# A change to a kernel

A Trainium2 kernel in raw Bass. Each change is traced through the code before it is run; then its result is given, and at the end why.

## The inputs

From the reference program:

~~~python
D_MODEL = 1024
BATCH = 1
SEQ = 512
DEPTH = 1
N_META = 16
EPS = 1e-6
NEG = -1e30
M_HEADS = 8
M_DQK = 64
M_DV = 128
M_CHUNK = 64
A_HEADS = 8
A_NOPE = 128
A_ROPE = 64
A_DV = 128
Q_LORA = 256
KV_LORA = 128
ROPE_THETA = 10000.0
Q_BLOCK = 128
N_EXPERTS = 32
TOP_K = 4
D_FF = 1024
SWIGLU_ALPHA = 1.702
SWIGLU_LIMIT = 7.0
MOE_BLOCK = 128
IN_SIZES = (M_HEADS * M_DQK, M_HEADS * M_DQK, M_HEADS * M_DV, M_HEADS * M_DV,
            2 * M_HEADS, 2 * M_HEADS, Q_LORA, KV_LORA, A_ROPE, 2 * D_MODEL)
D_IN = sum(IN_SIZES)
IN_OFFSETS = tuple(int(s) for s in np.cumsum(IN_SIZES)[:-1])
kernel_name = 'hybrid_mlstm_mla_moe_encoder'
_drawn_inputs = setup_inputs
def setup_inputs(seed: int = 0) -> dict:
    key = jax.random.key(seed)
    ks = jax.random.split(key, 22)
    f32 = jnp.float32
    def nrm(k, shape, scale):
        return jax.random.normal(k, shape, f32) * scale
    def gain(k, shape):
        return 1.0 + 0.02 * jax.random.normal(k, shape, f32)
    f_bias = jnp.linspace(3.0, 6.0, M_HEADS, dtype=f32)[None, None, :]
    return {
        'x': nrm(ks[0], (BATCH, SEQ, D_MODEL), 1.0),
        'meta_tokens': nrm(ks[1], (N_META, D_MODEL), 1.0),
        'norm_mix': gain(ks[2], (DEPTH, D_MODEL)),
        'w_in': nrm(ks[3], (DEPTH, D_MODEL, D_IN), D_MODEL ** -0.5),
        'm_b_i': nrm(ks[4], (DEPTH, 2, M_HEADS), 0.1),
        'm_b_f': f_bias + nrm(ks[5], (DEPTH, 2, M_HEADS), 0.1),
        'm_norm': gain(ks[6], (DEPTH, M_HEADS, M_DV)),
        'w_m_proj': nrm(ks[7], (DEPTH, M_HEADS * M_DV, D_MODEL), (M_HEADS * M_DV) ** -0.5),
        'a_w_uq': nrm(ks[8], (DEPTH, Q_LORA, A_HEADS, A_NOPE + A_ROPE), Q_LORA ** -0.5),
        'a_w_ukv': nrm(ks[9], (DEPTH, KV_LORA, A_HEADS, A_NOPE + A_DV), KV_LORA ** -0.5),
        'a_norm_q': gain(ks[10], (DEPTH, Q_LORA)),
        'a_norm_kv': gain(ks[11], (DEPTH, KV_LORA)),
        'w_a_proj': nrm(ks[12], (DEPTH, A_HEADS * A_DV, D_MODEL), (A_HEADS * A_DV) ** -0.5),
        'w_out': nrm(ks[13], (DEPTH, D_MODEL, D_MODEL), D_MODEL ** -0.5),
        'norm_ffn': gain(ks[14], (DEPTH, D_MODEL)),
        'w_router': nrm(ks[15], (DEPTH, D_MODEL, N_EXPERTS), D_MODEL ** -0.5),
        'b_router': nrm(ks[16], (DEPTH, N_EXPERTS), 0.01),
        'w1': nrm(ks[17], (DEPTH, N_EXPERTS, D_MODEL, 2 * D_FF), D_MODEL ** -0.5),
        'b1': nrm(ks[18], (DEPTH, N_EXPERTS, 2 * D_FF), 0.01),
        'w2': nrm(ks[19], (DEPTH, N_EXPERTS, D_FF, D_MODEL), D_FF ** -0.5),
        'b2': nrm(ks[20], (DEPTH, N_EXPERTS, D_MODEL), 0.01),
        'norm_final': gain(ks[21], (D_MODEL,)),
    }
def setup_inputs(seed=0):
    import zlib
    import numpy as np
    out = dict(_drawn_inputs(seed))
    spreads = {}
    factors = {'m_b_i': 22.425,
     'a_norm_q': 5.521,
     'a_norm_kv': 4.253,
     'b1': 21.918,
     'b2': 25.136,
     'norm_final': 7.527,
     'm_norm': 6.429,
     'norm_ffn': 2.782,
     'b_router': 3.472}
    for name, (base, spread) in spreads.items():
        noise = np.random.default_rng([zlib.crc32(name.encode()), seed]).standard_normal(out[name].shape)
        drawn = base * np.exp(spread * noise) if base else spread * noise
        out[name] = __import__('jax').numpy.asarray(drawn.astype(out[name].dtype))
    for name, factor in factors.items():
        out[name] = (out[name] * factor).astype(out[name].dtype)
    return out
~~~

## The kernel

This version passes the check below. Parts that the changes do not touch are left out, as marked.

~~~python
import numpy as np
from contextlib import ExitStack
import concourse.bass as bass
from concourse import mybir
F32 = mybir.dt.float32
BF16 = mybir.dt.bfloat16
I32 = mybir.dt.int32
ALU = mybir.AluOpType
ACT = mybir.ActivationFunctionType
AX = mybir.AxisListType
P = 128
D = 1024
KT = D // P
T = 512
META = 16
MT = T // P
TK = T + META
H = 8
PAIRS = H // 2
DQK, DV = 64, 128
NOPE, ROPE, ADV = 128, 64, 128
# ... lines 22 to 34 left out
TT = CAP // 32
QR = D // 4
NQ = 18
OVW = 24
# ... lines 39 to 42 left out
LAST_P = (E - 2) // PERIOD
PIECES = {0: 2, 1: 1, 2: 2}
SPARE = CAP
# ... lines 46 to 52 stand in the diff
    c = np.zeros((P, K_END), np.float32)
    s, t = np.arange(P)[:, None], np.arange(P)[None, :]
    c[:, K_ID:K_ID + P] = s == t
# ... lines 56 to 84 left out
    for h0 in (0, ROPE):
# ... lines 86 to 109 left out
class Steps:
    def __init__(self, eng, sem, start=0, per=None):
        self.eng, self.sem, self.start, self.per, self.n = eng, sem, start, per, 0
    def did(self, ins):
        ins.then_inc(self.sem, 1)
        self.n += 1
    def settle(self):
        self.eng.wait_ge(self.sem, self.start + self.n)
    def alone(self, ins):
        self.did(ins)
        self.settle()
# ... lines 121 to 130 left out
def build(ctx, nc, x, meta, norm_mix, w_in, m_b_i, m_b_f, m_norm, w_m_proj, w_uq, w_ukv, a_norm_q,
# ... lines 132 to 135 left out
    def sem(name):
        return ctx.enter_context(nc.semaphore(name))
    def dram(name, shape, dt):
        return nc.dram_tensor(name, shape, dt, kind="Internal").ap()
    def view(t, at, *dims):
        n = 1
        for d in dims:
            n *= d
        v = t[:, at:at + n]
        if len(dims) == 2:
            v = v.rearrange("p (a b) -> p a b", a=dims[0])
        elif len(dims) == 3:
            v = v.rearrange("p (a b c) -> p a b c", a=dims[0], b=dims[1])
        return v
    ct = sb("ct", K_END)
    ident, ones = ct[:, K_ID:K_ID + P], ct[:, K_ONE:K_ONE + P]
    mask_f, mask_b = ct[:, K_MF:K_MF + P], ct[:, K_MB:K_MB + P]
    before = ct[:, K_US:K_US + P]
# ... lines 154 to 158 left out
    ring = sb("ring", SLOTS * SLOT)
# ... lines 160 to 165 left out
    mix_sb = sb("mix_sb", KT * T)
# ... lines 167 to 173 left out
    def col(*dims):
        n = 1
        for d in dims:
            n *= d
        at_small[0] += n
        assert at_small[0] <= 1800, at_small
        return view(small, at_small[0] - n, *dims)
    g_mix = col(KT)
    g_q, g_kv = col(2), col(1)
    g_m = col(H)
# ... lines 184 to 193 stand in the diff
    hss, hrs = col(2, MT), col(2, MT)
    neg_max, row_sum, row_inv = col(8), col(8), col(8)
# ... lines 196 to 201 stand in the diff
    pe_ut, un_ready, rstd_ready, ut_ready = map(sem, ("pe_ut", "un_ready", "rstd_ready", "ut_ready"))
    sumsq_x = sem("sumsq_x")
    pad_ready, ones_ready = sem("pad_ready"), sem("ones_ready")
    half_bc = half_col.broadcast_to([P, MT])
    junk2 = view(at_sb, 0, T)
    u_meta = view(at_sb, 3 * D, KT, 32)
    KA = 280
# ... lines 209 to 218 stand in the diff
    pv_used, hss_ready, hrs_ready, h_ready, t_used = map(sem, ("pv_used", "hss_ready", "hrs_ready", "h_ready", "t_used"))
    at_w = sem("at_w")
    pe_aq, pe_ak, pe_av, pe_av2 = map(sem, ("pe_aq", "pe_ak", "pe_av", "pe_av2"))
    aq_ready, ar_ready, ak_ready, av_ready = map(sem, ("aq_ready", "ar_ready", "ak_ready", "av_ready"))
    pe_sc, max_ready, exp_ready, p_ready, pe_pt, ptx_ready, ptm_ready, pe_ao, ao_ready = map(
        sem, ("pe_sc", "max_ready", "exp_ready", "p_ready", "pe_pt", "ptx_ready", "ptm_ready", "pe_ao", "ao_ready"))
    gx_w = [sem(f"gx_w{n}") for n in range(4)]
    pe_g, gexp_ready, sig_ready, mix_ready = map(sem, ("pe_g", "gexp_ready", "sig_ready", "mix_ready"))
    wo_in, pe_h, h_out = map(sem, ("wo_in", "pe_h", "h_out"))
# ... lines 228 to 256 left out
    gains_in, wr_in, b1f_in, b1_ready, b1_selected, xt_ready, xt_stored, pe_xt, xtT_ready, pe_lg = map(sem, (
        "gains_in", "wr_in", "b1f_in", "b1_ready", "b1_selected", "xt_ready", "xt_stored", "pe_xt", "xtT_ready", "pe_lg"))
    ex_in, ex_ready, sel_ready, pe_pos, pos_used, xtT0_ready, wrg_ready, rows_ready, table_ready, spare_in, placed, tab_in, idx4_ready = map(sem, (
        "ex_in", "ex_ready", "sel_ready", "pe_pos", "pos_used", "xtT0_ready", "wrg_ready", "rows_ready", "table_ready", "spare_in", "placed", "tab_in", "idx4_ready"))
    g_all_ready, pe_gT, gT_ready, pe_b2, sum_added = map(sem, ("g_all_ready", "pe_gT", "gT_ready", "pe_b2", "sum_added"))
    chunk_in = [sem(f"chunk_in{c}") for c in range(SLOTS)]
    xg_in, y_out = [[sem(f"{name}{n}") for n in range(2)] for name in ("xg_in", "y_out")]
    idx_ready, xgT_ready, w1_used, w2_used, pe_hid, hid_used = map(sem, (
        "idx_ready", "xgT_ready", "w1_used", "w2_used", "pe_hid", "hid_used"))
    g_ready, s_ready, act_ready, actT_ready, pe_y, y_ready = map(sem, (
# ... lines 267 to 279 left out
    token_in, mine_ready, pe_last, last_added = map(sem, ("token_in", "mine_ready", "pe_last", "last_added"))
    out_ready, out_stored = sem("out_ready"), sem("out_stored")
    def slot(n):
        return n * SLOT
# ... lines 284 to 290 left out
    root = view(ring, slot(7), SLOT)
    zif, g_tmp, lf_hi = (view(mix_sb, (2 + n) * TK, TK) for n in range(3))
# ... lines 293 to 315 stand in the diff
    w_kv = view(ring, slot(0) + 1024, 2 * (NOPE + ADV))
    qn = view(ring, slot(1), 2, T)
# ... lines 318 to 328 left out
    xt_dram = dram("xt_dram", [T * 4, QR], F32)
# ... lines 330 to 384 left out
    def bank(b):
        return PS[:, b, :]
# ... lines 387 to 394 left out
    def passed(eng):
        eng.sem_inc(waits_passed, 1)
# ... lines 397 to 401 left out
    def _(sp):
        def load_x(m):
            dst, src = (xs[:, m, :], x[m * P:(m + 1) * P, :]) if m < MT else (meta_sb[0:META, :], meta)
            sp.dma_start(dst, src).then_inc(x_tile_in[m], 16)
# ... lines 406 to 412 left out
        sp.dma_start(w_misc[:, :, 0:C_CKV - C_IF], win[:, :, C_IF:C_CKV]).then_inc(misc_in, 16)
        sp.dma_start(rope_k, c_rope_k).then_inc(rope_in, 16)
# ... lines 415 to 421 stand in the diff
                sp.wait_ge(pe_v, i)
            sp.dma_start(wv_s, win[:, :, bass.ds(i * (2 * DV) + C_V, 2 * DV)]).then_inc(ml_w[1], 16)
            if again:
                sp.wait_ge(pe_o, i * 2)
            sp.dma_start(wo_s, win[:, :, bass.ds(i * (2 * DV) + C_O, 2 * DV)]).then_inc(ml_w[2], 16)
# ... lines 427 to 433 stand in the diff
            for k in range(2):
                for c, w0, w in ((0, 0, NOPE), (2 * NOPE, NOPE, ROPE)):
                    sp.dma_start(w_q[:, k, c:c + 2 * w].rearrange("p (h n) -> p h n", h=2),
                                 wuq[:, k, bass.ds(i * 2, 2), w0:w0 + w]).then_inc(at_w, 16)
            sp.dma_start(w_kv, wukv[:, bass.ds(i * (2 * (NOPE + ADV)), 2 * (NOPE + ADV))]).then_inc(at_w, 16)
# ... lines 439 to 445 stand in the diff
            load_gates(par, 0, win, C_G, par)
            load_gates(par, 1, wmp, 0, par)
        with sp.Fori(1, PAIRS) as i:
            load_at(i, True)
            for par in range(2):
                for n in range(2):
                    sp.wait_ge(pe_g, i * 4 + (2 * par + n - 3))
                    passed(sp)
                    load_gates(par, n, (win, wmp)[n], (C_G, 0)[n], i * 2 + par)
        for par in range(2):
            for n in range(2):
                sp.wait_ge(pe_g, 4 * PAIRS + 2 * par + n - 3)
                load_gates(par, n, (win, wap)[n], (C_G + D, 0)[n], par)
        sp.wait_ge(ao_ready, H + 1)
        sp.dma_start(w_o, wop).then_inc(wo_in, 16)
        with sp.Fori(1, KT // 2) as i:
            for par in range(2):
                for n in range(2):
                    sp.wait_ge(pe_g, i * 4 + (4 * PAIRS + 2 * par + n - 3))
# ... lines 465 to 467 left out
        sp.dma_start(gain_f, norm_ffn.partition_broadcast(P)).then_inc(gains_in, 16)
        sp.dma_start(gain_l, norm_final.partition_broadcast(P)).then_inc(gains_in, 16)
        def load_w1(c, e):
            sp.dma_start(w1_pair[c], w1v[:, bass.ds(e, 1), 2 * c:2 * c + 2, :].rearrange("p e k n -> p (e k n)")).then_inc(chunk_in[2 * c], 16)
        def load_w2(c, e, dst=w2_pair, sems=(8, 10)):
            sp.dma_start(dst[c], w2v[:, bass.ds(e, 1), 4 * c:4 * c + 4, :].rearrange("p e k n -> p (e k n)")).then_inc(chunk_in[sems[c]], 16)
# ... lines 474 to 480 left out
        def load_up(i, e):
            for c in range(2):
# ... lines 483 to 486 left out
                sp.dma_start(w1_half[c], w1v[:, bass.ds(e, 1), 4 * c:4 * c + 4, :].rearrange("p e k n -> p (e k n)")).then_inc(chunk_in[4 * c], 16)
# ... lines 488 to 543 left out
        with sp.If(over > 0):
# ... lines 545 to 548 left out
            with sp.Fori(0, over) as n:
                sp.wait_ge(y_out[0], n * 48 + PUTS)
                expert = sp.value_load(over_i[0:1, bass.ds(n, 1)], min_val=0, max_val=E - 1)
                first = sp.value_load(over_i[0:1, bass.ds(n + OVW, 1)], min_val=0, max_val=NQ - TT)
                for j in range(4):
                    sp.dma_start(tab_ov[32 * j:32 * j + 32], tab_by[bass.ds(expert, 1), bass.ds(first, TT), :, :].rearrange("e q p v -> p q (e v)")).then_inc(tabo_in, 16)
# ... lines 555 to 564 left out
    def _(pool):
        st = Steps(pool, pool_steps)
        with nc.allow_non_contiguous_dma(reason="small vectors turned to columns"):
# ... lines 568 to 571 left out
            for d in range(2):
                pool.dma_start(gate_bias[32 * d:32 * d + H, :], m_b_i[d].rearrange("(h a) -> h a", a=1)).then_inc(small_in, 16)
                pool.dma_start(gate_bias[64 + 32 * d:64 + 32 * d + H, :], m_b_f[d].rearrange("(h a) -> h a", a=1)).then_inc(small_in, 16)
# ... lines 575 to 585 left out
        st.did(nc.gpsimd.tensor_copy(w_by[:, :, :, 0:H], w_misc[:, :, 0:4 * H].rearrange(by, n=4)))
        st.did(nc.gpsimd.tensor_copy(w_by[:, :, :, H:H + 16], w_misc[:, :, C_KR - C_IF:C_G - C_IF].rearrange(by, n=4)))
        st.settle()
        pool.sem_inc(pad_ready, 1)
        st.alone(nc.gpsimd.memset(zeros, 0.0))
        def clear_plane(k):
            pool.dma_start(y_by[:, bass.ds(k, 1), :, :].rearrange("p k m n -> p (k m) n"),
                           zeros.unsqueeze(1).broadcast_to([P, MT, D])).then_inc(spare_zeroed, 16)
        pool.dma_start(acc_rows[T:T + SPARE, :], zeros[0:SPARE, :]).then_inc(spare_zeroed, 16)
        base = st.end()
        nc.gpsimd.memset(v_sb[:, 0:MT, :, DV:DV + 1], 1.0).then_inc(ones_ready, 1)
# ... lines 597 to 616 stand in the diff
        base += 2 * PAIRS
        base_p = base
        st = Steps(pool, pool_steps, base_p)
        pool.dma_start(pair.rearrange("p m k v -> p (m k v)"), c_pair).then_inc(wr_in, 16)
        pool.dma_start(w_r, w_router.rearrange("(k p) n -> p k n", p=P)).then_inc(wr_in, 16)
        pool.dma_start(b_r, b_router.partition_broadcast(P)).then_inc(wr_in, 16)
        with nc.allow_non_contiguous_dma(reason="a small vector turned to columns"):
            pool.dma_start(g_ffn, norm_ffn.rearrange("(k p) -> p k", p=P)).then_inc(wr_in, 16)
        pool.wait_ge(wr_in, 64)
        nc.gpsimd.tensor_tensor(w_r, w_r, g_ffn.unsqueeze(2).broadcast_to([P, KT, E]), ALU.mult).then_inc(wrg_ready, 1)
        pool.dma_start(tab_by.rearrange("e q p v -> e (q p v)"), c_spare).then_inc(spare_in, 16)
        pool.wait_ge(ao_ready, H + 1)
# ... lines 629 to 681 left out
        def gather_expert(i, r, at):
# ... lines 683 to 686 left out
            nc.gpsimd.tensor_copy(idx_g[n].unsqueeze(2), idx4[:, :, bass.ds(e, 1)]).then_inc(idx_ready, 1)
            pool.wait_ge(idx_ready, at)
            passed(pool)
            gather(n, [idx_g[n][:, t:t + 1] for t in range(g)])
        def put_expert(i, r, at, again=True):
# ... lines 692 to 697 left out
            nc.gpsimd.tensor_copy(idx_s[n].unsqueeze(2), put4[:, :, bass.ds(e, 1)]).then_inc(idx_ready, 1)
            pool.wait_ge(idx_ready, at)
# ... lines 700 to 738 left out
    def _(act):
        st = Steps(act, act_steps)
        with nc.allow_non_contiguous_dma(reason="a small vector turned to columns"):
            act.dma_start(g_mix, norm_mix.rearrange("(k p) -> p k", p=P)).then_inc(gain_in, 16)
        for n, m in enumerate(ORDER):
            r = P if m < MT else META
            src = xs[:, m, :] if m < MT else meta_sb[0:META, :]
            act.wait_ge(x_tile_in[m], 16)
            act.wait_ge(sumsq_x, n)
            nc.scalar.activation(junk[0:r, 0:D], src, ACT.Square, accum_out=ss[0:r, m:m + 1]).then_inc(sumsq_x, 1)
        act.wait_ge(sumsq_x, MT + 1)
        act.wait_ge(pe_misc, CKV_DONE)
        nc.scalar.activation(in_two(junk[:, 0:TK]), halves(4), ACT.Square).then_inc(sq_ready, 1)
        act.wait_ge(exp_in, 1)
        st.alone(nc.scalar.activation(g_tmp[64:128, :], g_tmp[64:128, :], ACT.Exp))
        nc.scalar.activation(g_tmp[64:128, :], g_tmp[64:128, :], ACT.Ln, bias=ct[64:128, K_ONE:K_ONE + 1]).then_inc(exp_out, 1)
# ... lines 755 to 761 stand in the diff
        for n in range(2):
            nc.scalar.activation(junk[:, TK + n * T:TK + (n + 1) * T], bank(6 + n), ACT.Square).then_inc(sq_ready, 1)
        act.wait_ge(pe_misc, SUM_Q_DONE)
        nc.scalar.activation(root[:, TK:TK + T], bank(3), ACT.Sqrt, scale=1.0 / QL, bias=eps_col).then_inc(root_ready, 1)
        act.wait_ge(pe_misc, KR_DONE)
        nc.scalar.copy(in_two(krT[0:ROPE, :]), PS[0:ROPE, 1:3, 0:HALF]).then_inc(kr_copied, 1)
        nc.scalar.copy(krT[ROPE:P, META:META + HALF], PS[ROPE:P, 1, 0:HALF]).then_inc(kr_copied, 1)
        nc.scalar.copy(krT[ROPE:P, META + HALF:TK], PS[ROPE:P, 2, 0:HALF - META]).then_inc(kr_copied, 1)
        nc.scalar.copy(krT[ROPE:P, 0:META], PS[ROPE:P, 2, HALF - META:HALF]).then_inc(kr_copied, 1)
# ... lines 771 to 786 stand in the diff
            if before:
                act.wait_ge(t_used, i * 2 + 1)
            for hh in range(2):
                act.wait_ge(pe_o, i * 2 + (hh + 1))
                nc.scalar.activation(o_sb[:, hh, :], bank(7 - hh), ACT.Exp, scale=-1.0).then_inc(oexp_ready, 1)
            for hh in range(2):
                act.wait_ge(pv_used, i * 2 + (hh + 1))
                for m in range(MT):
                    st.alone(nc.scalar.activation(junk2[:, 0:DV], h_sb[:, hh, m, :], ACT.Square, accum_out=hss[:, hh, m:m + 1]))
                act.sem_inc(hss_ready, 1)
            st.end()
        ml_pair(0, False)
        with act.Fori(1, PAIRS) as i:
            ml_pair(i, True)
        base += ACT_ML * PAIRS
        with act.Fori(0, PAIRS) as i:
# ... lines 803 to 806 left out
            for hh in range(2):
                nc.scalar.copy(kn[:, hh, hh * META:hh * META + T], bank(4 + hh)).then_inc(ak_ready, 1)
            def gate_exp(par):
                act.wait_ge(pe_g, i * 4 + (2 * par + 1))
                act.wait_ge(mix_ready, i * 2 + (par + 1))
                nc.scalar.activation(sg[:, par, :], bank(7), ACT.Exp, scale=-1.0).then_inc(gexp_ready, 1)
# ... lines 813 to 830 left out
        with act.Fori(0, KT // 2) as i:
            for par in range(2):
                act.wait_ge(pe_g, i * 4 + (4 * PAIRS + 2 * par + 1))
                act.wait_ge(mix_ready, i * 2 + (KT + par))
                nc.scalar.activation(sg[:, par, :], bank(2 * par), ACT.Sigmoid).then_inc(sig_ready, 1)
        st = Steps(act, act_steps, base)
# ... lines 837 to 845 left out
        def exp_gates(m):
            act.wait_ge(ex_in, m + 1)
            nc.scalar.activation(ex[:, m, :], ex[:, m, :], ACT.Exp).then_inc(ex_ready, 1)
# ... lines 849 to 904 left out
        act.dma_start(token_no, c_token.partition_broadcast(P)).then_inc(token_in, 16)
# ... lines 906 to 926 left out
    def _(dve):
        st = Steps(dve, dve_steps)
# ... lines 929 to 936 left out
        def turned(n, g):
            m = ORDER[n]
            c, w = (m * P, P) if m < MT else (T, META)
            src = bank(2 * (n % 2) + g)[:, 0:4 * w].rearrange("p (a b) -> p a b", a=4)
            gain = g_mix[:, 4 * g:4 * g + 4].unsqueeze(2).broadcast_to([P, 4, w])
            dve.wait_ge(pe_ut, 2 * n + g + 1)
            nc.vector.tensor_tensor(uT[:, 4 * g:4 * g + 4, c:c + w], src, gain, ALU.mult).then_inc(ut_ready, 1)
        for n, m in enumerate(ORDER):
            r = P if m < MT else META
            src = xs[:, m, :] if m < MT else meta_sb[0:META, :]
# ... lines 947 to 950 left out
            nc.vector.tensor_scalar(un[0:r, n % 2, :], src, rstd[0:r, m:m + 1], None, ALU.mult).then_inc(un_ready, 1)
# ... lines 952 to 964 left out
        dve.wait_ge(pe_misc, IF_DONE)
        dve.wait_ge(small_in, 112)
        st.alone(nc.vector.tensor_scalar(in_two(zif), halves(0), gate_bias, None, ALU.add))
        nc.vector.scalar_tensor_tensor(g_tmp[64:128, :], zif[64:128, :], -1.0, zif[64:128, :], ALU.mult, ALU.min).then_inc(exp_in, 1)
# ... lines 969 to 971 left out
        dve.wait_ge(exp_out, 1)
        st.alone(nc.vector.scalar_tensor_tensor(lf_hi[64:128, :], zif[64:128, :], 0.0, g_tmp[64:128, :], ALU.min, ALU.subtract))
        for row, src, p0 in ((li_row, zif, 0), (lf_row, lf_hi, 64)):
            st.did(nc.vector.tensor_copy(row[0:H, 0:META], src[p0:p0 + H, T:TK]))
            st.did(nc.vector.tensor_copy(row[0:H, META:TK], src[p0:p0 + H, 0:T]))
            st.did(nc.vector.tensor_copy(row[32:32 + H, 0:T], src[p0 + 32:p0 + 32 + H, 0:T][:, ::-1]))
        st.settle()
        st.alone(nc.vector.tensor_tensor_scan(b_row[0:64, :], lf_row[0:64, :], zero_row[0:64, :], 0.0, ALU.add, ALU.add))
        st.alone(nc.vector.tensor_tensor(a_row[0:64, :], li_row[0:64, :], b_row[0:64, :], ALU.subtract))
        st.alone(nc.vector.tensor_tensor_scan(top_row[0:64, :], a_row[0:64, :], a_row[0:64, :], 0.0, ALU.max, ALU.max))
        nc.vector.tensor_tensor(g_tmp[0:64, :], b_row[0:64, :], top_row[0:64, :], ALU.add).then_inc(exp_in, 1)
        st.alone(nc.vector.tensor_scalar(top_row[0:64, :], top_row[0:64, :], -1.0, None, ALU.mult))
        def natural(nat, row):
# ... lines 985 to 996 stand in the diff
        dve.sem_inc(gates_ready, 1)
        dve.wait_ge(root_ready, 1)
        st.alone(nc.vector.reciprocal(root[:, 0:TK], root[:, 0:TK]))
        st.alone(nc.vector.scalar_tensor_tensor(in_two(ckvT), halves(4), g_kv, in_two(root[:, 0:TK]), ALU.mult, ALU.mult))
        dve.sem_inc(low_used, 1)
        st.did(nc.vector.memset(ckv_meta, 0.0))
# ... lines 1003 to 1010 stand in the diff
        st.alone(nc.vector.reciprocal(root[:, TK:TK + T], root[:, TK:TK + T]))
        for n in range(2):
            st.did(nc.vector.scalar_tensor_tensor(cqT[:, n, :], bank(6 + n), g_q[:, n:n + 1], root[:, TK:TK + T], ALU.mult, ALU.mult))
        st.settle()
        dve.sem_inc(low_used, 1)
        base = st.end()
        for s in (t_used, ao_ready, mix_ready):
# ... lines 1018 to 1061 stand in the diff
                nc.vector.reciprocal(o_sb[:, hh, :], o_sb[:, hh, :]).then_inc(o_used, 1)
            output_gate(0)
            for hh in range(2):
                dve.wait_ge(pe_pv, i * 2 + (hh + 1))
                pv = PS[:, MT * hh:MT * (hh + 1), 0:2 * (DV + 1)].rearrange("p m (d c) -> p m d c", d=2)
                st.did(nc.vector.tensor_copy(rden[:, hh], pv[:, :, :, DV]))
                st.settle()
                st.alone(nc.vector.scalar_tensor_tensor(den[:, hh], rden[:, hh], -1.0, rden[:, hh], ALU.mult, ALU.max))
                st.alone(nc.vector.tensor_tensor(den[:, hh], den[:, hh], em_pair[:, :, :, hh], ALU.max))
                st.alone(nc.vector.reciprocal(rden[:, hh], den[:, hh]))
                for m in range(MT):
                    st.did(nc.vector.tensor_scalar(h_sb[:, hh, m, :], pv[:, m, 0, 0:DV], rden[:, hh, m, 0:1], None, ALU.mult))
                st.settle()
# ... lines 1075 to 1077 left out
                dve.sem_inc(pv_used, 1)
# ... lines 1079 to 1086 left out
        for hh in range(2):
            gated(PAIRS - 1, hh)
        dve.wait_ge(t_used, H + 1)
        base += DVE_ML * PAIRS
        dve.wait_ge(spare_zeroed, 16 * (1 + PAIRS))
        with dve.Fori(0, PAIRS) as i:
# ... lines 1093 to 1114 left out
            def gate_mix(par):
                dve.wait_ge(pe_g, i * 4 + (2 * par + 2))
                st.settle()
                nc.vector.tensor_tensor(mixT[:, bass.ds(i * 2 + par, 1), :], bank(7).unsqueeze(1), sg[:, par:par + 1, :], ALU.mult).then_inc(mix_ready, 1)
# ... lines 1119 to 1134 left out
            nc.vector.tensor_copy(prT[0][0:2 * META, MT, :], PS[0:2 * META, 6, :]).then_inc(ptm_ready, 1)
            gate_root(1, 0, T)
            gate_mix(1)
            for hh in range(2):
                dve.wait_ge(pe_ao, i * 2 + (hh + 1))
                nc.vector.tensor_copy(attT[:, bass.ds(i * 2 + hh, 1), :], bank(4 + hh).unsqueeze(1)).then_inc(ao_ready, 1)
# ... lines 1141 to 1155 left out
        st = Steps(dve, dve_steps, base)
# ... lines 1157 to 1247 left out
        last = MT - 1
# ... lines 1249 to 1276 left out
        def tokens(of, plane, v, st=st):
# ... lines 1278 to 1312 left out
        def activate(e, g, rows, gates, following=None, before=None, at=0):
# ... lines 1314 to 1360 left out
        def add_last(m):
# ... lines 1362 to 1364 left out
            rows = PS[:, 4 * (m % 2):4 * (m % 2) + 4, 0:QR]
            V.tensor_tensor(xo, xo, rows, ALU.add).then_inc(last_added, 1)
# ... lines 1367 to 1394 left out
    def _(pe):
# ... lines 1396 to 1420 left out
        with_u(PS[:, 5, 0:HALF], w_ckv, HALF, TK).then_inc(pe_misc, 1)
# ... lines 1422 to 1424 left out
        last.then_inc(pe_misc, 1)
# ... lines 1426 to 1428 left out
        last.then_inc(pe_misc, 1)
# ... lines 1430 to 1432 left out
        last.then_inc(pe_misc, 1)
# ... lines 1434 to 1438 left out
        last.then_inc(pe_misc, 1)
        def sum_cq():
            pe.wait_ge(sq_ready, 3)
            group(pe, bank(3), [(ones, junk[:, TK + n * T:TK + (n + 1) * T]) for n in range(2)]).then_inc(pe_misc, 1)
# ... lines 1443 to 1452 stand in the diff
                if hh == 1 and between is not None:
                    between()
                pe.wait_ge(h_ready, i * 2 + (hh + 1))
# ... lines 1456 to 1467 stand in the diff
                pe.wait_ge(pv_used, i * 2 - 1)
            if before:
# ... lines 1470 to 1475 left out
            with_u(PS[:, 1, 0:KA], wk_s, 0, KA)
            with_u(PS[:, 2, 0:TK - KA], wk_s, KA, TK).then_inc(pe_k, 1)
            if before:
# ... lines 1479 to 1490 stand in the diff
            last.then_inc(pe_v, 1)
# ... lines 1492 to 1524 stand in the diff
        ml_pair(0, False)
        with pe.Fori(1, PAIRS) as i:
# ... lines 1527 to 1533 left out
        def fill(i, par, n, k0, k1):
# ... lines 1535 to 1540 left out
            src = (uT[:, :, 0:T], hmT)[n]
# ... lines 1542 to 1545 left out
        def att_pair(i, filled=0):
# ... lines 1547 to 1564 left out
            def turn_p(m):
# ... lines 1566 to 1569 left out
                for hh in range(2):
                    for j in range(MT):
                        at = hh * (TK + META) + j * P
# ... lines 1573 to 1576 left out
            for m in range(MT):
# ... lines 1578 to 1582 left out
                for c in range(2):
                    for hh in range(2):
                        h0 = ROPE * hh
# ... lines 1586 to 1599 left out
        pe.wait_ge(pv_used, 2 * PAIRS - 1)
        att_start(0)
        turn_h(PAIRS - 1, lambda: fill(0, 0, 0, 0, KT // 2))
        pe.wait_ge(t_used, H + 1)
# ... lines 1604 to 1607 left out
        with pe.Fori(0, KT // 2) as i:
            for par in range(2):
                for n in range(2):
# ... lines 1611 to 1615 left out
                    src = (uT[:, :, 0:T], attT)[n]
# ... lines 1617 to 1668 left out
        last = MT - 1
# ... lines 1670 to 1695 left out
        def up(e, n, k, g, at=0, pieces=4):
# ... lines 1697 to 1807 left out
~~~

## The check

Each version is built for the chip and then run in the instruction-level simulator with its race detector on. The run must end, and the outputs must be finite and agree with the reference within bounds. A version can fail by a data race, a semaphore race, a deadlock, NaN or inf, wrong values, a read of memory that it has not written, or a refusal by the build. The simulator fills memory that was never written with NaN and refuses most reads of bytes that still belong to an earlier tile. The race detector takes semaphore waits and drains, with what follows from them, as order. Queue order serves between TensorE's matmuls and transposes, except in the row-tile case below; on another engine it does not order a compute instruction's write after an earlier compute instruction's read, whatever the distance. It also counts as data races, when nothing orders them, two engines on one PSUM bank and 32-partition quadrant, reads included; two matmuls from different row tiles of one tiling mode into one bank and quadrant; and two Pool instructions in which different Q7 cores both read or both write the same 16 partitions, the cores being counted from each operand's start partition. A wait on an engine's compute instruction covers its earlier compute instructions. Most reads of SBUF or PSUM bytes last written under another tensor's name are refused, padding included.

## Change 1, to the kernel above

~~~diff
--- before.py
+++ after.py
@@ -46,7 +46,7 @@
 PLANES = TOPK
 ROUND = 12582912.0
 AT_H, AT_END = MT + 1, 2 * MT + 1
-ACT_ML, DVE_ML, DVE_AT, DVE_MX = 24, 41, 30, 1
+ACT_ML, DVE_ML, DVE_AT, DVE_MX = 8, 44, 30, 1
 K_ID, K_ONE, K_MF, K_MB, K_US, K_IO, K_EPS, K_HALF, K_QTR, K_SEL, K_KNO, K_KEY, K_RNK, K_ROW, K_KCOL, K_END = (
     0, 128, 256, 384, 512, 640, 672, 673, 674, 676, 708, 836, 868, 900, 932, 933)
 def constant_tables():
@@ -184,10 +184,8 @@
     g_ffn = col(KT)
     gate_bias = col(1)
     ss, rstd = col(8), col(8)
-    a_col = col(MT + 1, 64)
-    em_col = col(MT, 64)
-    a_pair = col(MT + 1, 2, 2)
-    em_pair = col(MT, 2, 2)
+    a_col, em_col, ak_col = col(MT, 64), col(MT, 64), col(MT + 1, 64)
+    a_pair, em_pair, ak_pair = col(MT, 2, 2), col(MT, 2, 2), col(MT + 1, 2, 2)
     g_pair = col(2)
     den = col(2, MT, 2)
     rden = col(2, MT, 2)
@@ -196,6 +194,7 @@
     ckv_meta = col(3 * META)
     PS = ctx.enter_context(nc.psum_tensor("PS", [P, 8, BANK], F32))
     m_dram = dram("m_dram", [64, T], F32)
+    q_dram = dram("q_dram", [64, T], F32)
     dve_steps, act_steps, pool_steps = sem("dve_steps"), sem("act_steps"), sem("pool_steps")
     const_in, small_in, misc_in, rope_in = map(sem, ("const_in", "small_in", "misc_in", "rope_in"))
     x_tile_in = [sem(f"x_tile_in{m}") for m in range(MT + 1)]
@@ -209,10 +208,10 @@
     pe_misc = sem("pe_misc")
     CKV_DONE, IF_DONE, SUM_KV_DONE, CQ_DONE, KR_DONE, SUM_Q_DONE, GATES_TURNED = range(1, 8)
     sq_ready, root_ready, gates_ready, low_used = map(sem, ("sq_ready", "root_ready", "gates_ready", "low_used"))
-    exp_in, exp_out, m_stored = map(sem, ("exp_in", "exp_out", "m_stored"))
+    exp_in, exp_out, rows_stored = map(sem, ("exp_in", "exp_out", "rows_stored"))
     gain_in, ck_in, kr_ready, kr_copied = map(sem, ("gain_in", "ck_in", "kr_ready", "kr_copied"))
     ml_w = [sem(f"ml_w{n}") for n in range(3)]
-    ml_m = sem("ml_m")
+    ml_m, q_in_ready = sem("ml_m"), sem("q_in_ready")
     pe_q, pe_k, pe_v, pe_s, pe_o, pe_pv, pe_t = map(sem, ("pe_q", "pe_k", "pe_v", "pe_s", "pe_o", "pe_pv", "pe_t"))
     diag_ready, decay_ready, q_ready, k_ready, v_ready, s_used, oexp_ready, o_used = map(
         sem, ("diag_ready", "decay_ready", "q_ready", "k_ready", "v_ready", "s_used", "oexp_ready", "o_used"))
@@ -293,23 +292,25 @@
     li_row, lf_row, b_row = (view(at_sb, n * TK, TK) for n in range(3))
     a_row, top_row, zero_row = (view(ring, slot(10) + n * TK, TK) for n in range(3))
     a_nat, nm_nat, em_nat = (view(ring, slot(11) + n * TK, TK) for n in range(3))
-    a_rep = view(ring, slot(11) + 3 * TK, P)
+    qs_nat, ak_nat = (view(mix_sb, (5 + n) * TK, TK) for n in range(2))
     rope_k = view(mix_sb, 0, 2, TK)
     kr_by = view(ring, slot(6), 2, TK)
     ORDER = (0, 1, 2, MT, 3)
     wq_s, wk_s = view(ring, slot(0), KT, P), view(ring, slot(0) + KT * P, KT, P)
     wv_s, wo_s = view(ring, slot(1), KT, 2 * DV), view(ring, slot(2), KT, 2 * DV)
-    DEC = 9 * T
-    def dec_f(hh, j):
-        return view(ring, slot(3) + hh * DEC + j * T, T)
-    def dec_b(hh, j):
-        return view(ring, slot(3) + hh * DEC + (5 + j) * T, T)
     def diagonal(hh, d):
-        at = slot(3) + hh * DEC + d * 5 * T
-        return view(ring, at, MT, T + P)[:, :, 0:P]
+        return view(ring, slot(3) + (2 * hh + d) * T, T)
+    q_fall, q_in = view(ring, slot(4), 2, T), view(ring, slot(4) + 2 * T, 2, T)
+    k_in = [view(ring, slot(5) + d * T, MT, 2, DQK) for d in range(2)]
+    k_meta = view(ring, slot(5) + 2 * T, 2, DQK)
+    STATE = DV + 2
+    state_f = [view(ring, slot(6) + n * STATE, DV + 1) for n in range(MT)]
+    state_b = [view(ring, slot(6) + (MT + n) * STATE, DV + 1) for n in range(MT - 1)]
+    grown_f = [PS[:, 3 + n // 3, (n % 3) * (DV + 1):(n % 3 + 1) * (DV + 1)] for n in range(MT)]
+    grown_b = [PS[:, 2, 0:DV + 1], PS[:, 4, 2 * (DV + 1):3 * (DV + 1)], PS[:, 4, DV + 1:2 * (DV + 1)]]
     m_bc = view(ring, slot(8), 2, 2, T)
     v_sb = view(ring, slot(9), MT + 1, 2, DV + 1)
-    qT, kT = view(ring, slot(10), T), view(ring, slot(10) + T, T + P)
+    qT, kT = view(ring, slot(10), T), view(ring, slot(10) + T, TK)
     o_sb = view(ring, slot(11), 2, T)
     h_sb = view(ring, slot(11) + 2 * T, 2, MT, DV)
     w_q = view(ring, slot(0), 2, 2 * (NOPE + ROPE))
@@ -415,7 +416,7 @@
         sp.dma_start(perm, c_perm).then_inc(rope_in, 16)
         def load_ml(i, again):
             if again:
-                sp.wait_ge(pe_k, i)
+                sp.wait_ge(pe_k, i * 2 - 1)
             sp.dma_start(wq_s, win[:, :, bass.ds(i * P + C_Q, P)]).then_inc(ml_w[0], 16)
             sp.dma_start(wk_s, win[:, :, bass.ds(i * P + C_K, P)]).then_inc(ml_w[0], 16)
             if again:
@@ -427,7 +428,7 @@
         load_ml(0, False)
         with sp.Fori(1, PAIRS) as i:
             load_ml(i, True)
-        sp.wait_ge(pe_k, PAIRS)
+        sp.wait_ge(pe_k, 2 * PAIRS - 1)
         def load_at(i, again):
             if again:
                 sp.wait_ge(pe_av2, i)
@@ -439,7 +440,7 @@
         def load_gates(par, n, src, at, j):
             sp.dma_start(w_f[par][n], src[:, :, bass.ds(j * P + at, P)]).then_inc(gx_w[2 * par + n], 16)
         load_at(0, False)
-        sp.wait_ge(decay_ready, 2 * PAIRS)
+        sp.wait_ge(s_used, 3 * PAIRS)
         sp.dma_start(rope_q, c_rope[:, :, 0:T]).then_inc(rope_in, 16)
         sp.wait_ge(pe_pv, 2 * PAIRS)
         for par in range(2):
@@ -597,20 +598,29 @@
         nc.gpsimd.memset(v_sb[:, MT, :, DV:DV + 1], 0.0).then_inc(ones_ready, 1)
         pool.wait_ge(ones_ready, 2)
         nc.gpsimd.memset(v_sb[0:META, MT, :, DV:DV + 1], 1.0).then_inc(ones_ready, 1)
-        pool.wait_ge(m_stored, 16)
+        pool.wait_ge(rows_stored, 32)
         def norms(i):
             st = Steps(pool, pool_steps, i * 2 + base, 2)
             for hh in range(2):
                 for d in range(2):
                     src = m_dram[bass.ds(i * 2 + (32 * d + hh), 1), :]
                     pool.dma_start(m_bc[:, hh, d, :], src.partition_broadcast(P)).then_inc(ml_m, 16)
+            for hh in range(2):
+                for d in range(2):
+                    src = q_dram[bass.ds(i * 2 + (32 * d + hh), 1), :]
+                    pool.dma_start(q_fall[DQK * hh:DQK * hh + DQK, d, :], src.partition_broadcast(DQK)).then_inc(ml_m, 16)
             clear_plane(i)
+            pool.wait_ge(ml_m, i * 128 + 128)
+            pool.wait_ge(q_ready, i + 1)
+            passed(pool)
+            for d in range(2):
+                nc.gpsimd.tensor_tensor(q_in[:, d, :], qT, q_fall[:, d, :], ALU.mult).then_inc(q_in_ready, 1)
             for hh in range(2):
                 pool.wait_ge(hss_ready, i * 2 + (hh + 1))
                 passed(pool)
                 st.alone(nc.gpsimd.tensor_scalar(hrs[:, hh, :], hss[:, hh, :], 1.0 / DV, EPS, ALU.mult, ALU.add))
                 nc.gpsimd.tensor_tensor(hrs[:, hh, :], hrs[:, hh, :], half_bc, ALU.pow).then_inc(hrs_ready, 1)
-            pool.wait_ge(decay_ready, i * 2 + 2)
+            pool.wait_ge(decay_ready, i * 4 + 4)
             st.end()
         with pool.Fori(0, PAIRS) as i:
             norms(i)
@@ -755,7 +765,12 @@
         act.wait_ge(exp_in, 2)
         nc.scalar.activation(g_tmp[0:64, :], g_tmp[0:64, :], ACT.Exp, scale=-1.0).then_inc(exp_out, 1)
         act.wait_ge(gates_ready, 1)
-        act.dma_start(m_dram[:, :], nm_nat[0:64, META:TK]).then_inc(m_stored, 16)
+        act.dma_start(m_dram[:, :], nm_nat[0:64, META:TK]).then_inc(rows_stored, 16)
+        act.wait_ge(exp_in, 3)
+        st.alone(nc.scalar.activation(qs_nat[0:64, META:TK], qs_nat[0:64, META:TK], ACT.Exp))
+        act.dma_start(q_dram[:, :], qs_nat[0:64, META:TK]).then_inc(rows_stored, 16)
+        act.wait_ge(exp_in, 4)
+        nc.scalar.activation(ak_nat[0:64, :], ak_nat[0:64, :], ACT.Exp).then_inc(exp_out, 1)
         act.wait_ge(pe_misc, SUM_KV_DONE)
         nc.scalar.activation(in_two(root[:, 0:TK]), halves(2), ACT.Sqrt, scale=1.0 / KVL, bias=eps_col).then_inc(root_ready, 1)
         act.wait_ge(pe_misc, CQ_DONE)
@@ -771,16 +786,10 @@
         base = st.end()
         def ml_pair(i, before):
             st = Steps(act, act_steps, i * ACT_ML + base, ACT_ML)
-            act.wait_ge(ml_m, i * 64 + 64)
             for hh in range(2):
                 act.wait_ge(diag_ready, i * 16 + (8 * hh + 8))
-                for j in range(MT - 1):
-                    st.did(nc.scalar.activation(dec_f(hh, j)[:, (j + 1) * P:T], m_bc[:, hh, 0, (j + 1) * P:T], ACT.Exp, bias=a_pair[:, j, 0, hh:hh + 1]))
-                for j in range(1, MT):
-                    st.did(nc.scalar.activation(dec_b(hh, j)[:, 0:j * P], m_bc[:, hh, 1, 0:j * P], ACT.Exp, bias=a_pair[:, j, 1, hh:hh + 1]))
-                st.did(nc.scalar.activation(dec_f(hh, MT), m_bc[:, hh, 0, :], ACT.Exp, bias=a_pair[:, MT, 0, hh:hh + 1]))
-                st.did(nc.scalar.activation(diagonal(hh, 0), diagonal(hh, 0), ACT.Exp))
-                nc.scalar.activation(diagonal(hh, 1), diagonal(hh, 1), ACT.Exp).then_inc(decay_ready, 1)
+                for d in range(2):
+                    nc.scalar.activation(diagonal(hh, d), diagonal(hh, d), ACT.Exp).then_inc(decay_ready, 1)
                 if hh == 0:
                     act.wait_ge(pe_q, i + 1)
                     nc.scalar.mul(qT, bank(0), DQK ** -0.5).then_inc(q_ready, 1)
@@ -985,12 +994,30 @@
             st.did(nc.vector.tensor_copy(nat[0:32, :], row[0:32, :]))
             st.did(nc.vector.memset(nat[32:64, 0:META], 0.0))
             st.did(nc.vector.tensor_copy(nat[32:64, META:TK], row[32:64, 0:T][:, ::-1]))
+        def by_tile(t, p0, tiles):
+            return t[p0:p0 + 32, META + P * tiles.start:META + P * tiles.stop].rearrange("p (a b) -> p a b", b=P)
+        def at_tile(t, p0, first, n):
+            return t[p0:p0 + 32, first:first + (n - 1) * P + 1][:, ::P].unsqueeze(2).broadcast_to([32, n, P])
         natural(nm_nat, top_row)
         st.settle()
         dve.sem_inc(gates_ready, 1)
+        st.did(nc.vector.memset(qs_nat[32:64, META + (MT - 1) * P:TK], 0.0))
+        st.did(nc.vector.tensor_tensor(by_tile(qs_nat, 0, slice(0, MT)), by_tile(nm_nat, 0, slice(0, MT)),
+                                       at_tile(nm_nat, 0, META - 1, MT), ALU.subtract))
+        st.did(nc.vector.tensor_tensor(by_tile(qs_nat, 32, slice(0, MT - 1)), by_tile(nm_nat, 32, slice(0, MT - 1)),
+                                       at_tile(nm_nat, 32, META + P, MT - 1), ALU.subtract))
+        st.settle()
+        dve.sem_inc(exp_in, 1)
         natural(a_nat, a_row)
         st.settle()
-        st.did(nc.vector.tensor_copy(a_rep[0:64, :].rearrange("p (a b) -> p a b", a=8), a_nat[0:64, 0:META].unsqueeze(1).broadcast_to([64, 8, META])))
+        st.did(nc.vector.memset(ak_nat[32:64, 0:META], 0.0))
+        st.did(nc.vector.tensor_scalar(ak_nat[0:32, 0:META], a_nat[0:32, 0:META], nm_nat[0:32, META - 1:META], None, ALU.add))
+        st.did(nc.vector.tensor_tensor(by_tile(ak_nat, 0, slice(0, MT)), by_tile(a_nat, 0, slice(0, MT)),
+                                       at_tile(nm_nat, 0, META + P - 1, MT), ALU.add))
+        st.did(nc.vector.tensor_tensor(by_tile(ak_nat, 32, slice(0, MT)), by_tile(a_nat, 32, slice(0, MT)),
+                                       at_tile(nm_nat, 32, META, MT), ALU.add))
+        st.settle()
+        dve.sem_inc(exp_in, 1)
         dve.wait_ge(exp_out, 2)
         natural(em_nat, g_tmp)
         st.settle()
@@ -1003,8 +1030,9 @@
         st.settle()
         st.did(nc.vector.tensor_copy(ckv_meta[:, META:2 * META], ckvT[:, T:TK]))
         dve.wait_ge(pe_misc, GATES_TURNED)
-        st.did(nc.vector.tensor_copy(a_col[:, :, 0:40], PS[:, 3, 0:(MT + 1) * 40].rearrange("p (a b) -> p a b", a=MT + 1)))
-        st.did(nc.vector.tensor_copy(em_col[:, :, 0:40], PS[:, 3, 200:200 + MT * 40].rearrange("p (a b) -> p a b", a=MT)))
+        for n, columns in enumerate((a_col, em_col, ak_col)):
+            st.did(nc.vector.tensor_copy(columns[:, 0:MT, 0:40], PS[:, 3, n * MT * 40:(n + 1) * MT * 40].rearrange("p (a b) -> p a b", a=MT)))
+        st.did(nc.vector.tensor_copy(ak_col[0:META, MT, 0:H], PS[0:META, 3, 3 * MT * 40:3 * MT * 40 + H]))
         st.settle()
         dve.sem_inc(low_used, 1)
         dve.wait_ge(root_ready, 2)
@@ -1018,44 +1046,56 @@
             dve.sem_inc(s, 1)
         a_by = a_col.rearrange("p m (d g) -> p m d g", d=2)
         em_by = em_col.rearrange("p m (d g) -> p m d g", d=2)
+        ak_by = ak_col.rearrange("p m (d g) -> p m d g", d=2)
         def ml_pair(i, before):
             st = Steps(dve, dve_steps, i * DVE_ML + base, DVE_ML)
             st.did(nc.vector.tensor_copy(a_pair, a_by[:, :, :, bass.ds(i * 2, 2)]))
             st.did(nc.vector.tensor_copy(em_pair, em_by[:, :, :, bass.ds(i * 2, 2)]))
+            st.did(nc.vector.tensor_copy(ak_pair[:, 0:MT], ak_by[:, 0:MT, :, bass.ds(i * 2, 2)]))
+            st.did(nc.vector.tensor_copy(ak_pair[0:META, MT, 0], ak_by[0:META, MT, 0, bass.ds(i * 2, 2)]))
             st.settle()
-            dve.wait_ge(ml_m, i * 64 + 64)
+            dve.wait_ge(ml_m, i * 128 + 128)
             for hh in range(2):
                 for d, msk in enumerate((mask_f, mask_b)):
                     for j in range(MT):
-                        dst = (dec_f, dec_b)[d](hh, j)[:, j * P:(j + 1) * P]
+                        dst = diagonal(hh, d)[:, j * P:(j + 1) * P]
                         nc.vector.scalar_tensor_tensor(dst, m_bc[:, hh, d, j * P:(j + 1) * P], a_pair[:, j, d, hh:hh + 1], msk,
                                                        ALU.add, ALU.min).then_inc(diag_ready, 1)
-            dve.wait_ge(pe_k, i + 1)
+            dve.wait_ge(pe_k, i * 2 + 1)
             st.did(nc.vector.tensor_copy(kT[:, 0:KA], PS[:, 1, 0:KA]))
-            st.did(nc.vector.tensor_copy(kT[:, KA:T], PS[:, 2, 0:T - KA]))
-            nc.vector.tensor_copy(kT[:, T:T + P].rearrange("p (a b) -> p a b", a=8),
-                                  PS[:, 2, T - KA:TK - KA].unsqueeze(1).broadcast_to([P, 8, META])).then_inc(k_ready, 1)
+            nc.vector.tensor_copy(kT[:, KA:TK], PS[:, 2, 0:TK - KA]).then_inc(k_ready, 1)
             if before:
                 for hh in range(2):
                     gated(i - 1, hh)
                 dve.wait_ge(t_used, i * 2 + 1)
             st.did(nc.vector.tensor_copy(g_pair, g_m[:, bass.ds(i * 2, 2)]))
+            dve.wait_ge(pe_k, i * 2 + 2)
+            k_turned = bank(1).rearrange("p (j h c) -> p j h c", j=MT, h=2)
+            for d, (j0, j1) in enumerate(((0, MT - 1), (1, MT))):
+                st.did(nc.vector.tensor_tensor(k_in[d][:, j0:j1], k_turned[:, j0:j1], ak_pair[:, j0:j1, d, :].unsqueeze(3).broadcast_to([P, j1 - j0, 2, DQK]), ALU.mult))
+            nc.vector.tensor_tensor(k_meta[0:META], PS[0:META, 2, 0:P].rearrange("p (h c) -> p h c", h=2),
+                                    ak_pair[0:META, MT, 0, :].unsqueeze(2).broadcast_to([META, 2, DQK]), ALU.mult).then_inc(k_ready, 1)
             dve.wait_ge(pe_v, i + 1)
             for n in range(2):
                 st.did(nc.vector.tensor_copy(v_sb[:, 2 * n:2 * n + 2, :, 0:DV], bank(3 + n).rearrange("p (a b c) -> p a b c", a=2, b=2)))
             nc.vector.tensor_copy(v_sb[:, MT, :, 0:DV], PS[:, 2, 256:512].rearrange("p (b c) -> p b c", b=2)).then_inc(v_ready, 1)
-            dve.wait_ge(decay_ready, i * 2 + 2)
-            for j in range(MT + 1):
-                for hh in range(2):
-                    dve.wait_ge(pe_s, i * 10 + (2 * j + hh + 1))
-                    s = bank(2 * (j % 3) + hh)
-                    if j < MT:
-                        f, b = dec_f(hh, j)[:, j * P:T], dec_b(hh, j)[:, 0:(j + 1) * P]
-                        st.did(nc.vector.tensor_tensor(f, s[:, j * P:T], f, ALU.mult))
-                        nc.vector.tensor_tensor(b, s[:, 0:(j + 1) * P], b, ALU.mult).then_inc(s_used, 1)
-                    else:
-                        f = dec_f(hh, j)
-                        nc.vector.tensor_tensor(f, s, f, ALU.mult).then_inc(s_used, 1)
+            for hh in range(2):
+                dve.wait_ge(decay_ready, i * 4 + (2 * hh + 2))
+                dve.wait_ge(pe_s, i * 3 + (hh + 1))
+                st.did(nc.vector.tensor_tensor(diagonal(hh, 0), bank(hh), diagonal(hh, 0), ALU.mult))
+                nc.vector.tensor_tensor(diagonal(hh, 1), bank(hh), diagonal(hh, 1), ALU.mult).then_inc(s_used, 1)
+            def grow(new, old, fall, grown):
+                return nc.vector.scalar_tensor_tensor(new, old, fall, grown, ALU.mult, ALU.add)
+            dve.wait_ge(pe_s, i * 3 + 3)
+            st.did(nc.vector.tensor_copy(state_f[0], grown_f[0]))
+            st.did(nc.vector.tensor_copy(state_b[MT - 2], grown_b[MT - 2]))
+            st.settle()
+            for n in range(1, MT - 1):
+                st.did(grow(state_f[n], state_f[n - 1], q_fall[:, 0, n * P - 1:n * P], grown_f[n]))
+                m = MT - 2 - n
+                st.did(grow(state_b[m], state_b[m + 1], q_fall[:, 1, (m + 1) * P:(m + 1) * P + 1], grown_b[m]))
+                st.settle()
+            grow(state_f[MT - 1], state_f[MT - 2], q_fall[:, 0, (MT - 1) * P - 1:(MT - 1) * P], grown_f[MT - 1]).then_inc(s_used, 1)
             def output_gate(hh):
                 dve.wait_ge(oexp_ready, i * 2 + (hh + 1))
                 st.alone(nc.vector.tensor_scalar(o_sb[:, hh, :], o_sb[:, hh, :], 1.0, None, ALU.add))
@@ -1443,10 +1483,13 @@
         def turn_gates():
             pe.wait_ge(root_ready, 2)
             pe.wait_ge(gates_ready, 2)
+            pe.wait_ge(exp_out, 3)
             for m in range(MT):
-                nc.tensor.transpose(PS[:, 3, m * 40:(m + 1) * 40], a_nat[0:40, META + m * P:META + (m + 1) * P], ident[0:40, 0:40])
-                nc.tensor.transpose(PS[:, 3, 200 + m * 40:200 + (m + 1) * 40], em_nat[0:40, META + m * P:META + (m + 1) * P], ident[0:40, 0:40])
-            nc.tensor.transpose(PS[:, 3, MT * 40:(MT + 1) * 40], a_rep[0:40, :], ident[0:40, 0:40]).then_inc(pe_misc, 1)
+                c = slice(META + m * P, META + (m + 1) * P)
+                for n, rows in enumerate((a_nat, em_nat, ak_nat)):
+                    at = (n * MT + m) * 40
+                    nc.tensor.transpose(PS[:, 3, at:at + 40], rows[0:40, c], ident[0:40, 0:40])
+            nc.tensor.transpose(PS[0:META, 3, 3 * MT * 40:3 * MT * 40 + H], ak_nat[0:H, 0:META], ident[0:H, 0:H]).then_inc(pe_misc, 1)
         def turn_h(i, between=None):
             pe.wait_ge(pv_used, i * 2 + 2)
             for hh in range(2):
@@ -1456,12 +1499,27 @@
                 for m in range(MT):
                     last = nc.tensor.transpose(PS[:, 5 + hh, m * P:(m + 1) * P], h_sb[:, hh, m, :], ident)
                 last.then_inc(pe_t, 1)
-        def scores(i, j):
-            if j == MT:
-                passed(pe)
-            for hh in range(2):
-                h0 = DQK * hh
-                nc.tensor.matmul(bank(2 * (j % 3) + hh), kT[h0:h0 + DQK, j * P:(j + 1) * P], qT[h0:h0 + DQK, :], start=True, stop=True).then_inc(pe_s, 1)
+        def turn_k():
+            for j in range(MT):
+                nc.tensor.transpose(PS[:, 1, j * P:(j + 1) * P], kT[:, j * P:(j + 1) * P], ident)
+            nc.tensor.transpose(PS[0:META, 2, 0:P], kT[:, T:TK], ident).then_inc(pe_k, 1)
+        def scores():
+            for j in range(MT):
+                for hh in range(2):
+                    h0, c = DQK * hh, slice(j * P, (j + 1) * P)
+                    last = nc.tensor.matmul(PS[:, hh, c], kT[h0:h0 + DQK, c], qT[h0:h0 + DQK, c], start=True, stop=True)
+                    if j == MT - 1:
+                        last.then_inc(pe_s, 1)
+        def grown():
+            for d, j in ((0, MT), (0, 0), (0, 1), (0, 2), (1, 3), (1, 2), (1, 1)):
+                for hh in range(2):
+                    h0 = DQK * hh
+                    if j == MT:
+                        out, w, v = grown_f[0], k_meta[0:META, hh, :], v_sb[0:META, MT, hh, :]
+                    else:
+                        out, w, v = (grown_b[j - 1] if d else grown_f[j + 1]), k_in[d][:, j, hh, :], v_sb[:, j, hh, :]
+                    last = nc.tensor.matmul(out[h0:h0 + DQK], w, v, start=True, stop=True)
+            last.then_inc(pe_s, 1)
         def ml_pair(i, before):
             pe.wait_ge(ml_w[0], i * 32 + 32)
             if before:
@@ -1479,12 +1537,13 @@
                 turn_h(i - 1)
             else:
                 turn_gates()
+            pe.wait_ge(k_ready, i * 2 + 1)
+            turn_k()
             pe.wait_ge(ml_w[1], i * 16 + 16)
             if not before:
                 pe.wait_ge(low_used, 2)
             for m in range(MT):
                 group(pe, PS[:, 3 + m // 2, (m % 2) * 256:(m % 2 + 1) * 256], [(uT[:, k, m * P:(m + 1) * P], wv_s[:, k, :]) for k in range(KT)])
-            pe.wait_ge(k_ready, i + 1)
             for n in range(2):
                 for g in range(4):
                     last = nc.tensor.matmul(PS[32 * g:32 * g + 32, 2, 256:512], u_meta[:, 2 * g + n, :], wv_s[:, 2 * g + n, :], start=n == 0, stop=n == 1)
@@ -1492,33 +1551,29 @@
             if not before:
                 pe.wait_ge(ones_ready, 3)
             pe.wait_ge(q_ready, i + 1)
-            scores(i, 0)
+            pe.wait_ge(k_ready, i * 2 + 2)
+            scores()
             pe.wait_ge(ml_w[2], i * 16 + 16)
             with_u(bank(7), wo_s[:, :, 0:DV]).then_inc(pe_o, 1)
             pe.wait_ge(v_ready, i + 1)
-            scores(i, 1)
+            grown()
             if before:
                 pe.wait_ge(t_used, i * 2 + 1)
-            scores(i, 2)
-            pe.wait_ge(s_used, i * 10 + 2)
-            scores(i, 3)
             for k in range(KT):
-                if k == 3:
-                    pe.wait_ge(s_used, i * 10 + 4)
-                    scores(i, 4)
                 last = nc.tensor.matmul(bank(6), wo_s[:, k, DV:2 * DV], uT[:, k, 0:T], start=k == 0, stop=k == KT - 1)
             last.then_inc(pe_o, 1)
+            pe.wait_ge(q_in_ready, i * 2 + 2)
+            pe.wait_ge(s_used, i * 3 + 3)
             for hh in range(2):
-                if hh == 0:
-                    pe.wait_ge(s_used, i * 10 + 9)
-                else:
+                if hh == 1:
                     pe.wait_ge(oexp_ready, i * 2 + 2)
+                h = slice(DQK * hh, DQK * hh + DQK)
                 for m in range(MT):
-                    if hh == 0 and m == MT - 1:
-                        pe.wait_ge(s_used, i * 10 + 10)
                     c = slice(m * P, (m + 1) * P)
-                    fwd = [(dec_f(hh, j)[:, c], v_sb[:, j, hh, :]) for j in range(m + 1)] + [(dec_f(hh, MT)[:, c], v_sb[:, MT, hh, :])]
-                    bwd = [(dec_b(hh, j)[:, c], v_sb[:, j, hh, :]) for j in range(m, MT)]
+                    fwd = [(q_in[h, 0, c], state_f[m][h]), (diagonal(hh, 0)[:, c], v_sb[:, m, hh, :])]
+                    bwd = [(diagonal(hh, 1)[:, c], v_sb[:, m, hh, :])]
+                    if m < MT - 1:
+                        bwd = [(q_in[h, 1, c], state_b[m][h])] + bwd
                     group(pe, PS[:, MT * hh + m, 0:DV + 1], fwd)
                     last = group(pe, PS[:, MT * hh + m, DV + 1:2 * (DV + 1)], bwd)
                 last.then_inc(pe_pv, 1)
~~~

### Trace

1. Hunks in order.
- Constants: `ACT_ML` 24 to 8, `DVE_ML` 41 to 44.
- Columns: `ak_col` and `ak_pair` added in `small`; `a_col` and `a_pair` shrink to MT tiles.
- `q_dram` is added; `m_stored` becomes `rows_stored`; `q_in_ready` is added.
- Views: `qs_nat`, `ak_nat` in `mix_sb`; `diagonal` in slot 3, `q_fall`/`q_in` in 4, `k_in`/`k_meta` in 5, states in 6; `grown_f`/`grown_b` in PSUM banks 2, 3, 4; `kT` has TK columns.
- Sync queue: `pe_k` waits count two per pair; the `rope_q` load waits on `s_used`.
- Pool: four more DMAs per pair on `ml_m`, and the `q_in` products.
- ACT: two more Exps, the `q_dram` store, and of the decay Exps only the diagonal ones in the pair.
- DVE: `qs_nat`, `ak_nat`, gate columns, then the pair body with `k_in`, `k_meta` and states.
- PE: `turn_gates`, new `turn_k`, `scores`, `grown`; the wait on `k_ready` moves; the final groups are rewritten.

2. Do the step constants match? ACT has 2 heads x 4 `st.alone` = 8.
For DVE, the old visible count outside the pv loop is 2 (pairs) + 2 (kT) + 1 (g_pair) + 2 (v_sb) + 8 (scores) + 2 (output gates) = 17. The constant 41 therefore leaves 12 per head.
The new count is 4 + 1 + 1 + 2 + 2 + 2 + 6 (states: 2, then 2 in each of two trips) + 2 = 20, plus 24, which is 44. Both agree.

3. Does `small` overflow? Growth is 256 + 16 = 272 columns, small against the asserted 1800, and the full total cannot be formed from the printed lines. In `mix_sb`, `ak_nat` ends at 7 x 528 = 3696 of 4096. States take 7 x 130 = 910 columns. Each `grown_f` bank holds at most 3 x 129 = 387 of 512 columns.

4. Are the new row tables written before they are read? `qs_nat` rows 0:32 get four tiles. Rows 32:64 get three tiles plus `memset(qs_nat[32:64, META + (MT - 1) * P:TK], 0.0)`, so the Exp over `META:TK` reads written bytes.
`ak_nat` gets columns 0:16 of both halves and all four tiles. `exp_in` reaches 3 and 4 on DVE before DVE waits `exp_out`, and ACT's third `exp_out` comes from the `ak_nat` Exp. PE's `pe.wait_ge(exp_out, 3)` covers the `ak_nat` transposes, and no circular wait appears among them.

5. Are the new operands legal? `grow` takes one PSUM tensor (`grown`), an SBUF tensor and a per-partition SBUF scalar: one PSUM tensor input, as the Trainium skill's PSUM page requires of VectorE.
Pool's product uses SBUF only. `grown()` writes outputs starting at partition 0 or 64, legal column positions. `k_meta` uses contraction rows 0:16 at the same start as `v_sb[0:META]`. No refusal follows.

6. Counts on `pe_k` and `k_ready`. The k projection gives 2i+1 and `turn_k` gives 2i+2. `load_ml(i)` waits `i * 2 - 1`, the projection of pair i-1: 1, 3, 5 for i = 1, 2, 3, the last wait being 7.
DVE increments `k_ready` after the kT copy (2i+1) and after `k_meta` (2i+2). `q_in_ready` gains two and `s_used` three per pair; PE waits for exactly these totals.

7. Pool reuse of `q_fall`. At pair i it waits `ml_m` at 128i + 128, the full count of eight DMAs, so no partial DMA count is trusted. The next overwrite follows `hss_ready` of both heads. That follows `pv_used`, hence `pe_pv`, hence both `s_used` 3i+3 and `q_in_ready` 2i+2. Reuse of `q_fall` and `q_in` between pairs closes.

8. First use of slots 4 to 6. The `q_fall` DMA now starts after `rows_stored` 32 alone, which precedes PE's later misc groups. What occupied slot 4 at that time is in left-out lines (`w_misc` and `w_by` have no printed address), so this stays undecided.

9. PSUM bank 2 across PE and DVE. In pair 0, PE puts the tail of the k projection in bank 2 and DVE copies it: `nc.vector.tensor_copy(kT[:, KA:TK], PS[:, 2, 0:TK - KA]).then_inc(k_ready, 1)`. PE then runs `pe.wait_ge(k_ready, i * 2 + 1)` and `turn_k()`, which ends in `nc.tensor.transpose(PS[0:META, 2, 0:P], ...).then_inc(pe_k, 1)`, so `pe_k` = 2.
DVE passes `dve.wait_ge(pe_k, i * 2 + 2)`, makes two `k_in` products from bank 1, then reads `PS[0:META, 2, 0:P]` for `k_meta`: bank 2, partitions 0:16, quadrant 0. That read posts `k_ready` = 2.

10. What does PE do meanwhile? After `turn_k()` it waits `ml_w[1]` (a weight DMA) and, in pair 0, `low_used` 2, already posted by DVE before the pair. It computes v in banks 3 and 4, then issues
`nc.tensor.matmul(PS[32 * g:32 * g + 32, 2, 256:512], u_meta..., ...)`.
For g = 0 that writes bank 2, partitions 0:32, quadrant 0. Is `k_ready` 2 awaited first? The removed line is `pe.wait_ge(k_ready, i + 1)`, just before this loop. Its replacement, `pe.wait_ge(k_ready, i * 2 + 1)`, is above `turn_k()` and covers only the kT copy. `pe.wait_ge(k_ready, i * 2 + 2)` stands after `pe_v`, before `scores()`. So nothing holds the meta-v matmuls behind the `k_meta` read.

11. Could an indirect order close it? DVE's wait on `pe_v` comes after `k_meta` and orders only later DVE work. ACT and Pool give PE no signal between the two points: `q_ready`, `ones_ready` and `ml_w[2]` are all awaited later, and none carries `k_meta`. The reverse order is absent too, since DVE reads after only `pe_k` 2.
Disjoint columns (0:128 against 256:512) do not help: the Trainium skill's PSUM page says a different address in the same bank and quadrant still collides, and asks for guarding by bank x quadrant. A middle pair, i = 2, has the same shape: `k_ready` 5 awaited, 6 needed.

12. Remaining PSUM places. `scores()` writes banks 0 and 1 after `k_ready` 2i+2 and `q_ready`, so the `k_turned` reads of bank 1 are done. `grown()` writes banks 2, 3 and 4 after `v_ready`, which covers all DVE copies of v. The final groups write banks 0 to 7 after `s_used` 3i+3, and head 1 also after `oexp_ready`. These close.

13. Arithmetic in brief. Carry factors use `nm` at tile edges: forward growth takes `q_fall` at column n*128 - 1, backward at (m + 1)*128, matching `ak_nat` scaled by `nm` at the last or first column of a tile. No wrong factor is seen.

14. Weighing: the unordered pair in steps 9 to 11 is present on every schedule from pair 0, whatever the timing, because the detector asks for order. Step 8 is only possible and would be of the same class. No build refusal or deadlock was found ahead of it. The forecast is a data race: PE's meta-v write to bank 2 against DVE's `k_meta` read of that bank's first quadrant.

Verdict before the run: it fails with a data race (chance of passing: 4 in 100).

### Result

The version failed with a data race.

~~~text
PsumBankConflict: PSUM bank conflict (core 0): PE WRITE(PS) and the earlier DVE READ(PS) both use PSUM bank 2, partitions 0-31, and nothing orders them: the earlier instruction is DVE instruction #89 and engine PE is only synchronized with DVE instructions through #85.
Prior Instruction I-2225 : DVE TensorTensor out=[dt.float32@ring_set+11264:[[24576, 16], [1, 128]]] in=[dt.float32@PS_set+1024:[[4096, 16], [1, 128]], dt.float32@small_set+924:[[1800, 16], [1, 2], [0, 64]]] op=AluOpType.mult  update:S[k_ready]++1
Current Instruction I-3989 :  PE Matmult out=[dt.float32@PS_set+1280:[[4096, 32], [1, 256]]] in=[dt.float32@ring_set+2048:[[24576, 128], [1, 256]], dt.float32@at_sb_set+3072:[[4096, 128], [1, 32]]] start_tensor_calc=True stop_tensor_calc=False tile_size=(128, 32) tile_position=(0, 0) 
~~~

## Why change 1 failed

Another version passed the same check. Against the failing version (the hunks that bear on the fault; 12 others are left out):

~~~diff
--- before.py
+++ after.py
@@ -1544,6 +1550,7 @@
                 pe.wait_ge(low_used, 2)
             for m in range(MT):
                 group(pe, PS[:, 3 + m // 2, (m % 2) * 256:(m % 2 + 1) * 256], [(uT[:, k, m * P:(m + 1) * P], wv_s[:, k, :]) for k in range(KT)])
+            pe.wait_ge(k_ready, i * 2 + 2)
             for n in range(2):
                 for g in range(4):
                     last = nc.tensor.matmul(PS[32 * g:32 * g + 32, 2, 256:512], u_meta[:, 2 * g + n, :], wv_s[:, 2 * g + n, :], start=n == 0, stop=n == 1)
@@ -1551,7 +1558,6 @@
             if not before:
                 pe.wait_ge(ones_ready, 3)
             pe.wait_ge(q_ready, i + 1)
-            pe.wait_ge(k_ready, i * 2 + 2)
             scores()
             pe.wait_ge(ml_w[2], i * 16 + 16)
             with_u(bank(7), wo_s[:, :, 0:DV]).then_inc(pe_o, 1)
~~~

The conflict is in PSUM bank 2, partitions 0-31. `turn_k()` writes the turned meta keys to `PS[0:META, 2, 0:P]`, and DVE reads them for `k_meta`, which is I-2225, DVE #89. That read posts `k_ready` value `i * 2 + 2`.

PE, however, awaits only `pe.wait_ge(k_ready, i * 2 + 1)`, placed above `turn_k()`. It then issues the meta-value matmuls into `PS[32 * g:32 * g + 32, 2, 256:512]`, and I-3989 is the first, with g = 0.

The printed DVE order fits the message. The last kT copy is #85, then `g_pair`, two `k_in` products, and `k_meta` at #89. PE is synchronized only through #85. The wait for `i * 2 + 2` stands after these matmuls, just before `scores()`.

Before change 1, `pe.wait_ge(k_ready, i + 1)` stood directly before this loop and followed the last bank 2 read of that time. The repair restores this with `pe.wait_ge(k_ready, i * 2 + 2)` before the loop and drops the later copy, now redundant. That is real order, a cure.

Columns 0:128 and 256:512 are disjoint, but the PSUM page says a different address in one bank and quadrant still collides, so a chip is exposed. An overlap there raises `PSUM_COLLISION` and spoils data. Whether these two overlap in time is not run.

The trace in hindsight. The forecast was right. Steps 9 to 11 decided it: they name the `k_meta` read, the g = 0 matmul and the moved wait. The message gives the same pair, and #85 against #89 confirms the uncovered span.

Step 8 is false in "after `rows_stored` 32 alone": Pool also passes `pool.wait_ge(ones_ready, 2)` earlier on its queue. Its doubt about slot 4 rested on left-out lines. The message says nothing of that slot.

Step 4 is inexact in "before DVE waits `exp_out`": DVE passes `dve.wait_ge(exp_out, 1)` earlier, and only its wait for `exp_out` 2 comes after `exp_in` 4. Its conclusion stands. Steps 2, 3, 5 to 7, 12 and 13 recount correctly.

To carry over. When a semaphore wait is split or moved because a new read of a PSUM bank was added, check that every later TensorE write into that bank and quadrant, disjoint columns included, comes after a wait that covers the new read.
